# A change to a kernel

A Trainium2 kernel in Tile for eight cores. Each change is traced through the code before it is run; then its result is given, and at the end why.

## The inputs

From the reference program:

~~~python
D_MODEL = 1024
BATCH = 1
SEQ = 1024
DEPTH = 1
CHUNK = 64
Q_BLOCK = 128
A_HEADS = 8
A_HEAD_DIM = D_MODEL // 16
A_WIDTH = A_HEADS * A_HEAD_DIM
POOL_WINDOWS = (2, 4, 8, 16)
POOL_GROUPS = len(POOL_WINDOWS)
POOL_WIDTH = D_MODEL // 4
POOL_GROUP_DIM = POOL_WIDTH // POOL_GROUPS
CONV_WIDTH = D_MODEL // 4
CONV_K = 3
N_BRANCH = 3
MIX_WIDTH = A_WIDTH + POOL_WIDTH + CONV_WIDTH
D_FF = 4 * D_MODEL
RMS_EPS = 1e-6
NEG_INF = -1e30
IN_COLS = 3 * A_WIDTH + A_HEADS + POOL_WIDTH + 3 * CONV_WIDTH + N_BRANCH * D_MODEL
kernel_name = 'hybrid_fox_pool_conv_block'
_drawn_inputs = setup_float32
def setup_float32(seed: int = 0) -> dict:
    key = jax.random.key(0)
    ks = jax.random.split(key, 20)
    def nrm(k, shape, std):
        return jax.random.normal(k, shape, jnp.float32) * std
    d = D_MODEL
    branch_row_scale = jnp.concatenate([
        jnp.full((A_WIDTH,), A_WIDTH ** -0.5, jnp.float32),
        jnp.full((POOL_WIDTH,), POOL_WIDTH ** -0.5, jnp.float32),
        jnp.full((CONV_WIDTH,), CONV_WIDTH ** -0.5, jnp.float32)])
    return {
        'x': nrm(ks[0], (BATCH, SEQ, d), 1.0),
        'c': nrm(ks[1], (BATCH, d), 1.0),
        'w_ada': nrm(ks[2], (DEPTH, d, 6 * d), 0.5 * d ** -0.5),
        'b_ada': nrm(ks[3], (DEPTH, 6 * d), 0.02),
        'g_mix_pre': 1.0 + nrm(ks[4], (DEPTH, d), 0.05),
        'g_mix_post': 1.0 + nrm(ks[5], (DEPTH, d), 0.05),
        'g_ff_pre': 1.0 + nrm(ks[6], (DEPTH, d), 0.05),
        'g_ff_post': 1.0 + nrm(ks[7], (DEPTH, d), 0.05),
        'w_in': nrm(ks[8], (DEPTH, d, IN_COLS), d ** -0.5),
        'b_f': 3.0 + nrm(ks[9], (DEPTH, A_HEADS), 0.1),
        'w_pool': nrm(ks[10], (DEPTH, POOL_GROUPS, POOL_GROUP_DIM, POOL_GROUP_DIM), POOL_GROUP_DIM ** -0.5),
        'pool_scale': 1.0 + nrm(ks[11], (DEPTH, POOL_WIDTH), 0.1),
        'conv_w': nrm(ks[12], (DEPTH, CONV_K, CONV_WIDTH), CONV_K ** -0.5),
        'w_branch': nrm(ks[13], (DEPTH, MIX_WIDTH, d), 1.0) * branch_row_scale[None, :, None],
        'w_out': nrm(ks[14], (DEPTH, d, d), d ** -0.5),
        'w_ff1': nrm(ks[15], (DEPTH, d, D_FF), d ** -0.5),
        'w_ff2': nrm(ks[16], (DEPTH, D_FF, d), D_FF ** -0.5),
    }
def setup_float32(seed=0):
    import zlib
    import numpy as np
    out = dict(_drawn_inputs(seed))
    spreads = {}
    factors = {'g_mix_post': 3.491,
     'g_ff_pre': 3.494,
     'g_ff_post': 4.117,
     'b_f': 64.0,
     'pool_scale': 3.445}
    for name, (base, spread) in spreads.items():
        noise = np.random.default_rng([zlib.crc32(name.encode()), seed]).standard_normal(out[name].shape)
        drawn = base * np.exp(spread * noise) if base else spread * noise
        out[name] = __import__('jax').numpy.asarray(drawn.astype(out[name].dtype))
    for name, factor in factors.items():
        out[name] = (out[name] * factor).astype(out[name].dtype)
    return out
def setup_inputs():
    return {k: jnp.asarray(v).astype(jnp.bfloat16) for k, v in setup_float32(0).items()}
~~~

## The kernel

This version passes the check below. Lines that stand in the diff are not repeated here, as marked.

~~~python
import contextlib
import ml_dtypes
import numpy as np
import concourse.bass as bass
from concourse import mybir
from concourse.replica_groups import get_cc_xor_peer_info
BF = mybir.dt.bfloat16
F32 = mybir.dt.float32
ALU = mybir.AluOpType
ACT = mybir.ActivationFunctionType
ENG = mybir.EngineType
EPS = 1e-6
NEG = -1e30
NAT = 193
def input_shard_spec():
    cores = ("core_a", "core_b", "hbm")
    return {
        "c": (None, cores),
        "w_ada": (None, cores, None),
        "w_ff1": (None, None, "hbm"),
        "w_ff2": (None, "hbm", None),
    }
def _consts():
    bf = ml_dtypes.bfloat16
    i = np.arange(128)
    ident = np.eye(128, dtype=np.float32)
    mask_qk = np.where(i[None, :] > i[:, None], NEG, 0.0)
    mask_kq = mask_qk.T.copy()
    def shift(k):
        return (i[:, None] == i[None, :] - k).astype(np.float32), (i[:, None] == i[None, :] - k + 128).astype(np.float32)
    s1, s1x = shift(1)
    s2, s2x = shift(2)
    cb = np.concatenate([ident, mask_qk, mask_kq, s1, s2, s1x, s2x], axis=1).astype(bf)
    band = np.zeros((8, 128, 4, 128), np.float32)
    for h in range(8):
        w = (2, 4, 8, 16)[h // 2]
        d = i[None, :] - i[:, None]
        main = ((d >= 0) & (d < w)).astype(np.float32)
        cross = ((d + 128 >= 0) & (d + 128 < w)).astype(np.float32)
        band[h, :, 0] = main / w - ident
        band[h, :, 1] = cross / w
        first = main / np.minimum(i[None, :] + 1, w) - ident
        hi = first.astype(bf).astype(np.float32)
        band[h, :, 2] = hi
        band[h, :, 3] = first - hi
    cf = np.concatenate([np.triu(np.ones((128, 128), np.float32)), np.ones((128, 128), np.float32)], axis=1)
    return cb, cf, band.reshape(8, 128, 512).astype(bf)
def kernel(tc, ins, outs):
    nc = tc.nc
    G8 = [list(range(8))]
    cb_np, cf_np, band_np = _consts()
    d_cb = nc.inline_tensor(cb_np, name="c_cb")
    d_cf = nc.inline_tensor(cf_np, name="c_cf")
    d_band = nc.inline_tensor(band_np, name="c_band")
    x_d = ins["x"][0]
    w_in = ins["w_in"][0]
    w_in_v = w_in.rearrange("(t p) c -> p t c", p=128)
    w_ada = ins["w_ada"][0]
    wbr_v = ins["w_branch"][0].rearrange("(t p) c -> p t c", p=128)
    wout_v = ins["w_out"][0].rearrange("(t p) c -> p t c", p=128)
    wf1_v = ins["w_ff1"][0].rearrange("(t p) c -> p t c", p=128)
    wf2_v = ins["w_ff2"][0].rearrange("(t p) c -> p t c", p=128)
    out_d = outs[0][0]
    pe, dve, act, gp = nc.tensor, nc.vector, nc.scalar, nc.gpsimd
    with contextlib.ExitStack() as es:
        es.enter_context(nc.allow_non_contiguous_dma(reason="small parameter loads"))
        es.enter_context(nc.allow_low_precision(reason="bf16 matmul operands"))
        sb = es.enter_context(tc.sbuf_pool(name="sb", bufs=1))
        ps = es.enter_context(tc.psum_pool(name="ps", bufs=1))
        def pa(shape, dt=F32, nm="pa"):
            return ps.tile(shape, dt, name=nm, tag="a", bufs=3)
        def pq1(shape, dt=F32, nm="pq1"):
            return ps.tile(shape, dt, name=nm, tag="q", bufs=1)
        def pb(nm="pb"):
            return ps.tile([128, 1024], F32, name=nm, tag="b", bufs=2)
        free = []
        def exchange(out, in_, **kw):
            r = free.pop(0)
            inc = bc.remote_dma_broadcast_einops(out, in_, remote_sem=r, **kw)
            bc.wait_inc(r, inc, acquire=[out])
        def peer_of(arm, xor):
            p = get_cc_xor_peer_info(arm.logical, xor)
            return dict(pid=p.peer_pid, routing_id=p.peer_routing_id, dma_engine_mask=p.peer_dma_mask)
        def swap(cc, sem, out, in_):
            for arm in tc.SwitchCoreId([ENG.Pool], n=128):
                cc.remote_dma(out, in_, remote_sem=sem, **peer_of(arm, 1))
            cc.wait_inc(sem, 16, acquire=[out])
        ld = nc.sync.dma_start
        es.enter_context(tc.manual_schedule(engines={ENG.PE, ENG.Activation, ENG.DVE, ENG.Pool, ENG.SP}))
# ... lines 90 to 105 stand in the diff
            gp.dma_start(out=vrow[48 + 8 * n : 56 + 8 * n], in_=ins[nm][0].rearrange("(t c) -> t c", c=128))
# ... lines 107 to 119 stand in the diff
        for i in range(5, 8):
            ld(out=xt[:, i], in_=xv[:, i])
        bfb = sb.tile([128, 1], BF, name="bfb")
        ld(out=bfb[:], in_=ins["b_f"][:, bass.ds(pid, 1)].broadcast_to([128, 1]))
        cwr = sb.tile([128, 3, 32], BF, name="cwr")
        ld(out=cwr[:], in_=ins["conv_w"][:, :, bass.ds(pid * 32, 32)].broadcast_to([128, 3, 32]))
        wg = sb.tile([128, 3, 8, 128], BF, name="wg", tag="wg")
        ld(out=wg[:, 1], in_=w_in_v[:, :, bass.ds(pid * 128 + 2568 + 1024, 128)])
        cf = sb.tile([128, 256], F32, name="cf")
        ld(out=cf[:], in_=d_cf[:, :])
        ld(out=cb[:, 1:7].rearrange("p a b -> p (a b)"), in_=d_cb[:, 128:896])
        ld(out=wg[:, 2], in_=w_in_v[:, :, bass.ds(pid * 128 + 2568 + 2048, 128)])
        band = sb.tile([128, 4, 128], BF, name="band")
        ld(out=band[:].rearrange("p a b -> p (a b)"), in_=d_band[bass.ds(pid, 1), :, :].rearrange("o p c -> p (o c)"))
        ld(out=wg[:, 0], in_=w_in_v[:, :, bass.ds(pid * 128 + 2568, 128)])
        wpl = sb.tile([128, 2, 128], BF, name="wpl")
        dve.memset(wpl[:], 0.0)
        for g in range(4):
            q = (g % 2) * 64
            ld(out=wpl[q : q + 64, g // 2, q : q + 64], in_=ins["w_pool"][0, g])
        psc = sb.tile([128, 2], BF, name="psc")
        ld(out=psc[:], in_=ins["pool_scale"][0].rearrange("(b p) -> p b", p=128))
        for i in range(4):
            ld(out=wa2[:, i * 1024 : i * 1024 + 1024], in_=w_ada[:, 2048 + i * 1024 : 3072 + i * 1024])
        xown = sb.tile([128, 1024], BF, name="xown")
        ld(out=xown[:], in_=x_d[bass.ds(pid * 128, 128), :])
        wbr = sb.tile([128, 8, 1024], BF, name="wbr", tag="wbr")
        for t in (4, 5, 6, 7, 0, 1, 2, 3):
            ld(out=wbr[:, t], in_=wbr_v[:, t])
        wout = sb.tile([128, 8, 1024], BF, name="wout")
        for t in range(8):
            ld(out=wout[:, t], in_=wout_v[:, t])
        ev1 = sb.tile([128, 8, 16], F32, name="ev1")
        ev2 = sb.tile([128, 8, 32], F32, name="ev2")
        pcr = sb.tile([128, 2, 8, 32], BF, name="pcr")
        grcv = sb.tile([128, 8, 3, 128], BF, name="grcv")
        rcv = sb.tile([128, 8, 64], BF, name="rcv")
        bc_block = tc.collective(replica_groups=G8, shared_outs=[ev1[:], ev2[:], pcr[:], grcv[:], rcv[:]], sems=6)
        bc = bc_block.__enter__()
        free += list(bc.sems)
        ones = sb.tile([128, 128], BF, name="ones")
        dve.memset(ones[:], 1.0)
        epsc = sb.tile([128, 2], F32, name="epsc")
        dve.memset(epsc[:, 0:1], EPS)
        dve.memset(epsc[:, 1:2], 4.0 * EPS)
        eps1, eps4 = epsc[:, 0:1], epsc[:, 1:2]
        wz = sb.tile([128, 512], BF, name="wz")
        dve.memset(wz[:], 0.0)
        def warm(n):
            p = pa([128, 512], F32, "warm")
            for _ in range(n):
                pe.matmul(p[:], lhsT=ones[:], rhs=wz[:], start=True, stop=True)
        def rsqrt(out, in_, bias):
            act.activation(out, in_, ACT.Ln, scale=1.0 / 1024, bias=bias)
            act.activation(out, out, ACT.Exp, scale=-0.5)
        th = sb.tile([128, 1], F32, name="th")
        act.activation(th[:], ccol[:], ACT.Exp, scale=-1.0)
        sc = sb.tile([128, 1], BF, name="sc")
# ... lines 178 to 198 stand in the diff
        gp.memset(QT[64:128], 0.0)
        gp.memset(KT[64:128], 0.0)
        gp.memset(QT[64:67], 1.0)
        gp.memset(KT[96:98], 1.0)
        gp.memset(V[:, :, 64:65], 1.0)
        hT = sb.tile([128, 8, 1024], BF, name="hT", tag="D")
        ss = sb.tile([128, 8], F32, name="ss")
        dg = sb.tile([128, 8, 128], BF, name="dg")
        def stats(i, eng):
            sq = sb.tile([128, 1024], BF, name="sq", tag="sq" if eng is act else "sq2")
            if eng is act:
                act.activation(sq[:], xt[:, i], ACT.Square, accum_out=ss[:, i : i + 1])
            else:
# ... lines 212 to 219 stand in the diff
            dst = hT[:, t, hf * 512 : hf * 512 + 512]
            if eng is act:
                act.activation(dst, p, ACT.Identity, scale=A1[:, t : t + 1], bias=B1[:, t : t + 1])
            else:
# ... lines 224 to 239 stand in the diff
        dve.tensor_tensor(m1[:], m1[:], vT[:, 0:16], ALU.add)
        B1 = m1[:, 0:8]
        dve.scalar_tensor_tensor(A1[:], m1[:, 8:16], 1.0, vT[:, 48:56], ALU.add, ALU.mult)
        for t in range(8):
            modulate(t, 0, pbank[t], act if t % 2 else dve)
        fn = sb.tile([128, 8], F32, name="fn")
# ... lines 246 to 273 stand in the diff
                dve.tensor_copy(cu[:, i2], p[:, :, 97:129])
# ... lines 275 to 297 stand in the diff
        def gate(n, hf):
            p = pa([128, 512], F32, "pg")
# ... lines 300 to 316 stand in the diff
        cum = sb.tile([128, 8], F32, name="cum")
        c3 = sb.tile([128, 8, 3], BF, name="c3")
        dve.tensor_copy(c3[:, :, 0], pcum[:])
        dve.tensor_tensor(cum[:], pcum[:], c3[:, :, 0], ALU.subtract)
# ... lines 321 to 335 stand in the diff
        pcs = sb.tile([128, 8, 2, 32], BF, name="pcs")
        pp = pq1([128, 2, 8, 32], F32, "pp")
        pe.matmul(pp[:, 0, 1:8], lhsT=band[:, 0], rhs=up[:, 1:8], start=True, stop=False)
        pe.matmul(pp[:, 0, 1:8], lhsT=band[:, 1], rhs=up[:, 0:7], start=False, stop=True)
        pe.matmul(pp[:, 0, 0], lhsT=band[:, 2], rhs=up[:, 0], start=True, stop=False)
        pe.matmul(pp[:, 0, 0], lhsT=band[:, 3], rhs=up[:, 0], start=False, stop=True)
        pe.matmul(pp[:, 1], lhsT=ident, rhs=cuk[:, 0], start=True, stop=False)
        for k in (1, 2):
            pe.matmul(pp[:, 1, 1:8], lhsT=cb[:, 4 + k], rhs=cuk[:, k, 0:7], start=False, stop=False)
        for k in (1, 2):
            pe.matmul(pp[:, 1], lhsT=cb[:, 2 + k], rhs=cuk[:, k], start=False, stop=k == 2)
        negm = sb.tile([128, 8], F32, name="negm")
        nm2 = sb.tile([128, 8, 2], BF, name="nm2")
        def s_max(i):
            n = (i + 1) * 128
            p = pa([128, 512], F32, "pS") if i < 4 else pb("pS")
            q = slice(i * 128, i * 128 + 128)
            for c0 in range(0, n, 512):
                c1 = min(n, c0 + 512)
                pe.matmul(p[:, c0:c1], lhsT=QT[0:67, q], rhs=KT[0:67, c0:c1], start=True, stop=c1 != n)
            pe.matmul(p[:, q], lhsT=ident, rhs=mask_qk, start=False, stop=True)
            dve.tensor_reduce(negm[:, i : i + 1], p[:, 0:n], mybir.AxisListType.X, ALU.max, negate=True)
        def m_split(hf):
            sl = slice(hf * 4, hf * 4 + 4)
            dve.tensor_copy(nm2[:, sl, 0], negm[:, sl])
            dve.tensor_tensor(nm2[:, sl, 1], negm[:, sl], nm2[:, sl, 0], ALU.subtract)
        def m_rows(hf):
            p = pq1([128, 512], F32, "pm")
            for i in range(4):
                pe.matmul(p[96:98, i * 128 : (i + 1) * 128], lhsT=nm2[:, hf * 4 + i], rhs=ident, start=True, stop=True)
            act.copy(QT[96:98, hf * 512 : hf * 512 + 512], p[96:98])
        PT = sb.tile([128, 8, 1024], BF, name="PT", tag="E")
        snd = sb.tile([128, 8, 64], BF, name="snd")
        def s_exp(hf, js):
            for j in js:
                k = slice(j * 128, j * 128 + 128)
                c0 = max(j * 128, hf * 512)
                c1 = hf * 512 + 512
                p = pa([128, 512], F32, "pST")
                o = c0 - hf * 512
                diag = c0 == j * 128
                pe.matmul(p[:, o:512], lhsT=KT[0:98, k], rhs=QT[0:98, c0:c1], start=True, stop=not diag)
                if diag:
                    pe.matmul(p[:, o : o + 128], lhsT=ident, rhs=mask_kq, start=False, stop=True)
                act.activation(PT[:, j, c0:c1], p[:, o:512], ACT.Exp)
        def p_v(hf):
            po = pq1([128, 4, 65], F32, "po")
            for i in range(4):
                q = slice((hf * 4 + i) * 128, (hf * 4 + i) * 128 + 128)
                for j in range(hf * 4 + i + 1):
                    pe.matmul(po[:, i], lhsT=PT[:, j, q], rhs=V[:, j], start=j == 0, stop=j == hf * 4 + i)
            rs = sb.tile([128, 4, 1], F32, name="rs", bufs=2)
            dve.reciprocal(rs[:], po[:, :, 64:65])
            dve.tensor_tensor(snd[:, hf * 4 : hf * 4 + 4], po[:, :, 0:64], rs[:].broadcast_to([128, 4, 64]), ALU.mult)
        for i in range(4):
            s_max(i)
        m_split(0)
        act.copy(pcs[:, :, 0], pp[:, 0])
# ... lines 394 to 411 stand in the diff
        A2 = sb.tile([128, 8], F32, name="A2")
        B2 = m2[:, 8:16]
# ... lines 414 to 423 stand in the diff
        wpT = sb.tile([128, 2, 128], BF, name="wpT")
        pw = pa([128, 2, 128], BF, "pwp")
        for b_ in range(2):
# ... lines 427 to 468 stand in the diff
            p = pb("pbr")
            p4 = p[:].rearrange("p (f b r) -> p f b r", f=4, b=2)
            for df in range(4):
                fs = slice((f + df) * 128, (f + df) * 128 + 128)
                for t in range(2):
                    pe.matmul(p4[:, df, 0], lhsT=wb2[:, t, fs], rhs=brT[:, 4 + t], start=t == 0, stop=t == 1)
                for t in range(2):
# ... lines 476 to 487 stand in the diff
                fs = slice((f + df) * 128, (f + df) * 128 + 128)
                for t in range(4):
# ... lines 490 to 518 stand in the diff
        dve.tensor_scalar(dg2[:, 0], ident, r2, None, ALU.mult)
        dve.tensor_scalar(dg2[:, 1], ident, r2, rs_, ALU.mult, ALU.mult)
        h2T = sb.tile([128, 2, 8, 128], BF, name="h2T")
        yrcv = sb.tile([128, 1024], BF, name="yrcv")
        fall = sb.tile([128, 2, 8, 512], BF, name="fall", tag="wbr")
        p2p = es.enter_context(tc.collective(replica_groups=G8, shared_outs=[h2T[:, 1], yrcv[:], fall[:]], sems=6))
        for q in range(2):
            pT = pa([128, 4, 128], F32, "ph2")
            for t in range(4):
                fs = slice((q * 4 + t) * 128, (q * 4 + t) * 128 + 128)
                pe.matmul(pT[:, t], lhsT=xown[:, fs], rhs=dg2[:, 0], start=True, stop=False)
                pe.matmul(pT[:, t], lhsT=yg[:, fs], rhs=dg2[:, 1], start=False, stop=True)
            for t in range(4):
                tt = q * 4 + t
                if q:
                    dve.tensor_scalar(h2T[:, 0, tt], pT[:, t], A2[:, tt : tt + 1], B2[:, tt : tt + 1], ALU.mult, ALU.add)
                else:
                    act.activation(h2T[:, 0, tt], pT[:, t], ACT.Identity, scale=A2[:, tt : tt + 1], bias=B2[:, tt : tt + 1])
        swap(p2p, p2p.sems[0], h2T[:, 1], h2T[:, 0])
        x1 = sb.tile([128, 1024], F32, name="x1", tag="wa1")
        dve.scalar_tensor_tensor(x1[:], yg[:], rs_, xown[:], ALU.mult, ALU.add)
        hid = sb.tile([128, 2, 16, 128], BF, name="hid", tag="wa2")
        for rw in range(2):
            for c4 in range(4):
                p = pa([128, 4, 128], F32, "pf1")
                for c in range(4):
                    ch = (c4 * 4 + c) * 128
                    for t in range(8):
                        pe.matmul(p[:, c], lhsT=wf1[ch // 1024][:, t, ch % 1024 : ch % 1024 + 128], rhs=h2T[:, rw, t], start=t == 0, stop=t == 7)
                rl = sb.tile([128, 4, 128], BF, name="rl", bufs=2)
                act.activation(rl[:], p[:], ACT.Relu)
                dve.tensor_tensor(hid[:, rw, c4 * 4 : c4 * 4 + 4], rl[:], rl[:], ALU.mult)
        def ff2(p, rw, hf, more):
            for c in range(16):
                pe.matmul(p, lhsT=hid[:, rw, c], rhs=wf2[c // 8][:, c % 8, hf * 512 : hf * 512 + 512], start=c == 0, stop=c == 15 and not more)
        ysnd = sb.tile([128, 1024], BF, name="ysnd")
        for hf in range(2):
            p = pa([128, 512], F32, "py2")
            ff2(p[:], 1, hf, False)
            if hf:
                dve.tensor_copy(half(ysnd, hf), p[:])
            else:
                act.copy(half(ysnd, hf), p[:])
        swap(p2p, p2p.sems[1], yrcv[:], ysnd[:])
        s2 = sb.tile([128, 2], F32, name="s2")
        b2 = sb.tile([128, 1], F32, name="b2")
        tmp = sb.tile([128, 2, 512], BF, name="tmp")
        p2 = [pa([128, 512], F32, f"pz{hf}") for hf in range(2)]
        for hf in range(2):
            ff2(p2[hf][:], 0, hf, True)
            pe.matmul(p2[hf][:], lhsT=ident, rhs=half(yrcv, hf), start=False, stop=True)
            j1 = sb.tile([128, 512], BF, name="j1", tag="sq")
            act.activation(j1[:], p2[hf][:], ACT.Square, accum_out=s2[:, hf : hf + 1])
            if hf == 0:
                dve.tensor_scalar(b2[:], s2[:, 0:1], 1.0 / 1024, EPS, ALU.mult, ALU.add)
            dve.tensor_tensor(tmp[:, hf], p2[hf][:], half(gall[:, 1], hf), ALU.mult)
        rsqrt(s2[:, 1:2], s2[:, 1:2], b2[:])
        fin = sb.tile([128, 2, 512], BF, name="fin")
        out_v = out_d.rearrange("(r p) c -> p r c", p=128)
        for hf in range(2):
            dve.scalar_tensor_tensor(fin[:, hf], tmp[:, hf], s2[:, 1:2], half(x1, hf), ALU.mult, ALU.add)
        for arm in tc.SwitchCoreId([ENG.Pool, ENG.SP], n=128):
            rank = arm.logical % 8
            if rank == 0:
                ld(out=out_v[:, 0], in_=fin[:].rearrange("p a b -> p (a b)"))
                for die in range(2):
                    for hf in range(2):
                        rows = slice(1, 4) if die == 0 else slice(4, 8)
                        p2p.wait_inc(p2p.sems[2 + die * 2 + hf], (3 * 16, 4 * 8)[die], acquire=[fall[:, hf, rows]])
                        ld(out=out_v[:, rows, hf * 512 : hf * 512 + 512], in_=fall[:, hf, rows])
            else:
                for hf in range(2):
                    p2p.remote_dma(fall[:, hf, rank], fin[:, hf], remote_sem=p2p.sems[2 + rank // 4 * 2 + hf], **peer_of(arm, rank))
~~~

## The check

Each version is built for the chip and then run in the instruction-level simulator with its race detector on. The run must end, and the outputs must be finite and agree with the reference within bounds. A version can fail by a data race, a semaphore race, a deadlock, NaN or inf, wrong values, a read of memory that it has not written, or a refusal by the build. The simulator fills memory that was never written with NaN and refuses most reads of bytes that still belong to an earlier tile. Tile gives a tile its slot at its first write; tiles of one tag take their slots in the order in which the code first writes them, while other ready work may be reordered; a deadlock over slots is found when the kernel is built.

## Change 1, to the kernel above

~~~diff
--- before.py
+++ after.py
@@ -90,16 +90,17 @@
         act.preload_act_table_set("natural_log_exp_and_others")
         ccol = sb.tile([128, 1], BF, name="ccol")
         ld(out=ccol[:], in_=ins["c"][0].rearrange("(p o) -> p o", o=1))
+        wa1 = sb.tile([128, 2048], BF, name="wa1", tag="wa1")
+        wa2 = sb.tile([128, 4096], BF, name="wa2", tag="wa2")
+        ld(out=wa1[:, 0:1024], in_=w_ada[:, 0:1024])
+        ld(out=wa1[:, 1024:2048], in_=w_ada[:, 1024:2048])
         xt = sb.tile([128, 8, 1024], BF, name="xt", tag="B")
         xv = x_d.rearrange("(t p) c -> p t c", p=128)
         ld(out=xt[:, 0], in_=xv[:, 0])
         ld(out=xt[:, 1], in_=xv[:, 1])
-        wa1 = sb.tile([128, 2048], BF, name="wa1", tag="wa1")
-        wa2 = sb.tile([128, 4096], BF, name="wa2", tag="wa2")
-        ld(out=wa1[:, 0:1024], in_=w_ada[:, 0:1024])
-        ld(out=wa1[:, 1024:2048], in_=w_ada[:, 1024:2048])
         cb = sb.tile([128, 7, 128], BF, name="cb")
         ld(out=cb[:, 0], in_=d_cb[:, 0:128])
+        ident, mask_qk, mask_kq = cb[:, 0], cb[:, 1], cb[:, 2]
         vrow = sb.tile([80, 128], BF, name="vrow")
         gp.dma_start(out=vrow[0:48], in_=ins["b_ada"][0].rearrange("(j c) -> j c", c=128))
         for n, nm in enumerate(("g_mix_pre", "g_mix_post", "g_ff_pre", "g_ff_post")):
@@ -107,13 +108,16 @@
         ld(out=xt[:, 2], in_=xv[:, 2])
         ld(out=xt[:, 3], in_=xv[:, 3])
         pid = nc.sync.partition_id()
+        hold = sb.tile([1, 2, 64], F32, name="hold")
+        m1 = sb.tile([128, 16], F32, name="m1")
+        m1m = sb.tile([128, 16], F32, name="m1m")
+        ld(out=hold[:, 0, 0:16], in_=m1m[0:1])
         wn = sb.tile([128, 8, NAT], BF, name="wn")
         wqk = sb.tile([128, 8, 128], BF, name="wqk")
         ld(out=wn[:, :, 0:64], in_=w_in_v[:, :, bass.ds(pid * 64 + 1024, 64)])
         ld(out=wn[:, :, 64:65], in_=w_in_v[:, :, bass.ds(pid + 1536, 1)])
         for n in range(4):
             ld(out=wn[:, :, 65 + 32 * n : 97 + 32 * n], in_=w_in_v[:, :, bass.ds(pid * 32 + 1544 + 256 * n, 32)])
-        ident, mask_qk, mask_kq = cb[:, 0], cb[:, 1], cb[:, 2]
         ld(out=xt[:, 4], in_=xv[:, 4])
         ld(out=wqk[:, :, 0:64], in_=w_in_v[:, :, bass.ds(pid * 64, 64)])
         ld(out=wqk[:, :, 64:128], in_=w_in_v[:, :, bass.ds(pid * 64 + 512, 64)])
@@ -178,21 +182,18 @@
         dve.tensor_scalar(th[:], th[:], 1.0, None, ALU.add)
         dve.reciprocal(th[:], th[:])
         dve.tensor_tensor(sc[:], th[:], ccol[:], ALU.mult)
-        def mod_part(w, n, nm, every):
-            mine = sb.tile([128, n], F32, name=nm + "_m")
-            red = sb.tile([128, n], F32, name=nm)
+        def mod_part(w, n, mine, every):
             p = pq1([128, n], F32, "pmod")
             for j in range(n):
                 pe.matmul(p[:, j : j + 1], lhsT=w[:, j * 128 : j * 128 + 128], rhs=sc[:], start=True, stop=True)
             dve.tensor_copy(mine[:], p[:])
             exchange(every[:], mine[:], repeat="R p f -> S p R f")
-            return red
         warm(6)
-        m1 = mod_part(wa1, 16, "m1", ev1)
-        warm(8)
+        mod_part(wa1, 16, m1m, ev1)
         vT = sb.tile([128, 80], F32, name="vT")
         pv = pq1([128, 80], BF, "pv")
         pe.transpose(pv[:], vrow[:], ident[0:80, 0:80])
+        warm(7)
         QT = sb.tile([128, 1024], BF, name="QT", tag="qt")
         KT = sb.tile([128, 1024], BF, name="KT", tag="kt")
         V = sb.tile([128, 8, 65], BF, name="V")
@@ -212,8 +213,7 @@
                 dve.scalar_tensor_tensor(sq[:], xt[:, i], 1.0, xt[:, i], ALU.mult, ALU.mult, accum_out=ss[:, i : i + 1])
         def diag(i, n):
             rsqrt(ss[:, i : i + n], ss[:, i : i + n], eps1)
-            for k in range(i, i + n):
-                dve.tensor_scalar(dg[:, k], ident, ss[:, k : k + 1], None, ALU.mult)
+            dve.tensor_tensor(dg[:, i : i + n], ident.unsqueeze(1).broadcast_to([128, n, 128]), ss[:, i : i + n].unsqueeze(2).broadcast_to([128, n, 128]), ALU.mult)
         def normT(out, i, t):
             pe.matmul(out, lhsT=xt[:, i, t * 128 : t * 128 + 128], rhs=dg[:, i], start=True, stop=True)
         def modulate(t, hf, p, eng):
@@ -224,16 +224,15 @@
                 dve.tensor_scalar(dst, p, A1[:, t : t + 1], B1[:, t : t + 1], ALU.mult, ALU.add)
         stats(0, act)
         stats(1, dve)
-        diag(0, 2)
         dve.tensor_copy(vT[:], pv[:])
         stats(2, act)
         stats(3, dve)
-        diag(2, 2)
+        diag(0, 4)
         bb = [pb("pt0"), pb("pt1")]
         pbank = [bb[0][:, 0:512], bb[0][:, 512:1024], bb[1][:, 0:512], bb[1][:, 512:1024]]
         pbank += [pa([128, 512], F32, "pt")[:] for _ in range(3)] + [pq1([128, 512], F32, "pt")[:]]
-        for i in range(4):
-            for t in range(8):
+        for t in range(8):
+            for i in range(4):
                 normT(pbank[t][:, i * 128 : i * 128 + 128], i, t)
         A1 = sb.tile([128, 8], F32, name="A1")
         dve.tensor_reduce(m1[:], ev1[:].rearrange("p r j -> p j r"), mybir.AxisListType.X, ALU.add)
@@ -246,28 +245,31 @@
         up = sb.tile([128, 8, 32], BF, name="up")
         cu = sb.tile([128, 8, 32], F32, name="cu")
         cgb = sb.tile([128, 8, 32], F32, name="cgb")
-        def z_nat(hf):
+        def z_nat(hf, between=None):
             pn = [pb(f"pn{b}")[:].rearrange("p (i c) -> p i c", i=2) for b in range(2)]
             for t in range(8):
                 for b in range(2):
                     for i in range(2):
                         row = hf * 512 + (b * 2 + i) * 128
                         pe.matmul(pn[b][:, i, 0:NAT], lhsT=hT[:, t, row : row + 128], rhs=wn[:, t], start=t == 0, stop=t == 7)
+                if between:
+                    between(t)
             return pn
-        def z_qk(hf, between=None):
+        def z_qk(hf):
             cols = slice(hf * 512, hf * 512 + 512)
             pq = pq1([128, 512], F32, "pqk")
             for t in range(8):
                 pe.matmul(pq[:], lhsT=wqk[:, t], rhs=hT[:, t, cols], start=t == 0, stop=t == 7)
-                if between:
-                    between(t)
             act.mul(QT[0:64, cols], pq[0:64], 0.125)
             dve.tensor_copy(KT[0:64, cols], pq[64:128])
+        def z_f(hf, pn):
+            for b in range(2):
+                i2 = slice(hf * 4 + b * 2, hf * 4 + b * 2 + 2)
+                dve.tensor_scalar(fn[:, i2].unsqueeze(2), pn[b][:, :, 64:65], bfb[:], None, ALU.add)
         def z_evac(hf, pn):
             for b in range(2):
                 i2 = slice(hf * 4 + b * 2, hf * 4 + b * 2 + 2)
                 p = pn[b]
-                dve.tensor_scalar(fn[:, i2].unsqueeze(2), p[:, :, 64:65], bfb[:], None, ALU.add)
                 act.copy(V[:, i2, 0:64], p[:, :, 0:64])
                 act.copy(cgb[:, i2], p[:, :, 129:161])
                 dve.tensor_copy(up[:, i2], p[:, :, 65:97])
@@ -275,23 +277,37 @@
                 dve.tensor_tensor(cu[:, i2], cu[:, i2], p[:, :, 161:193], ALU.mult)
         for i in range(4, 8):
             stats(i, act if i % 2 else dve)
-            if i % 2:
-                diag(i - 1, 2)
+        diag(4, 4)
         pn = z_nat(0)
-        def between(t):
+        def normT1(t):
+            if t > 7:
+                return
             p = pa([128, 512], F32, "pt")
             for i in range(4, 8):
                 normT(p[:, (i - 4) * 128 : (i - 3) * 128], i, t)
             modulate(t, 1, p[:], act if t % 2 else dve)
+        z_f(0, pn)
         z_evac(0, pn)
-        z_qk(0, between)
+        z_qk(0)
+        normT1(0)
+        normT1(1)
         wf1 = [sb.tile([128, 8, 1024], BF, name=f"wf1_{n}", tag="BH"[n]) for n in range(2)]
         def load_f1(n):
             for t in range(8):
                 ld(out=wf1[n][:, t], in_=wf1_v[:, t, n * 1024 : n * 1024 + 1024])
         load_f1(0)
         load_f1(1)
-        pn = z_nat(1)
+        pn = z_nat(1, lambda t: normT1(t + 2))
+        fa = sb.tile([128, 8], F32, name="fa")
+        sp = sb.tile([128, 16], F32, name="sp")
+        dve.memset(sp[:, 8:9], 0.0)
+        z_f(1, pn)
+        act.activation(fa[:], fn[:], ACT.Abs)
+        act.activation(fa[:], fa[:], ACT.Exp, scale=-1.0)
+        act.activation(fa[:], fa[:], ACT.Ln, bias=1.0)
+        dve.tensor_scalar(fn[:], fn[:], 0.0, None, ALU.min)
+        dve.tensor_tensor(sp[:, 0:8], fa[:], fn[:], ALU.subtract)
+        dve.tensor_tensor_scan(sp[:, 9:16], sp[:, 8:9].broadcast_to([128, 7]), sp[:, 0:7], 0.0, ALU.add, ALU.add)
         z_evac(1, pn)
         z_qk(1)
         gsnd = sb.tile([128, 3, 1024], BF, name="gsnd", tag="s6")
@@ -300,17 +316,6 @@
             for t in range(8):
                 pe.matmul(p[:], lhsT=wg[:, n, t], rhs=hT[:, t, hf * 512 : hf * 512 + 512], start=t == 0, stop=t == 7)
             act.activation(gsnd[:, n, hf * 512 : hf * 512 + 512], p[:], ACT.Tanh, scale=0.5)
-        m2 = mod_part(wa2, 32, "m2", ev2)
-        fa = sb.tile([128, 8], F32, name="fa")
-        sp = sb.tile([128, 16], F32, name="sp")
-        act.activation(fa[:], fn[:], ACT.Abs)
-        act.activation(fa[:], fa[:], ACT.Exp, scale=-1.0)
-        act.activation(fa[:], fa[:], ACT.Ln, bias=1.0)
-        dve.tensor_scalar(fn[:], fn[:], 0.0, None, ALU.min)
-        dve.tensor_tensor(sp[:, 0:8], fa[:], fn[:], ALU.subtract)
-        dve.memset(sp[:, 8:9], 0.0)
-        dve.tensor_tensor_scan(sp[:, 9:16], sp[:, 8:9].broadcast_to([128, 7]), sp[:, 0:7], 0.0, ALU.add, ALU.add)
-        gate(1, 0)
         pcum = pa([128, 8], F32, "pcum")
         pe.matmul(pcum[:], lhsT=cf[:, 0:128], rhs=sp[:, 0:8], start=True, stop=False)
         pe.matmul(pcum[:], lhsT=cf[:, 128:256], rhs=sp[:, 8:16], start=False, stop=True)
@@ -321,15 +326,18 @@
         dve.tensor_copy(c3[:, :, 1], cum[:])
         dve.tensor_tensor(cum[:], cum[:], c3[:, :, 1], ALU.subtract)
         dve.tensor_copy(c3[:, :, 2], cum[:])
-        gate(1, 1)
+        gate(1, 0)
+        m2m = sb.tile([128, 32], F32, name="m2m")
+        mod_part(wa2, 32, m2m, ev2)
         for hf in range(2):
-            prow = pq1([128, 512], F32, "prow")
+            prow = (pa if hf else pq1)([128, 512], F32, "prow")
             for i in range(4):
                 pe.matmul(prow[64:67, i * 128 : (i + 1) * 128], lhsT=c3[:, hf * 4 + i], rhs=ident, start=True, stop=True)
             if hf:
                 act.copy(KT[64:67, 512:1024], prow[64:67])
             else:
                 dve.tensor_copy(KT[64:67, 0:512], prow[64:67])
+        gate(1, 1)
         cuk = sb.tile([128, 3, 8, 32], BF, name="cuk")
         for k in range(3):
             dve.tensor_tensor(cuk[:, k], cu[:], cwr[:, 2 - k : 3 - k].broadcast_to([128, 8, 32]), ALU.mult)
@@ -394,18 +402,13 @@
         dve.tensor_tensor(pcs[:, :, 1], pp[:, 1], cgb[:], ALU.mult)
         exchange(pcr[:], pcs[:], rearrange="R p S b f -> S p b R f")
         gate(2, 0)
+        m_rows(0)
         s_max(4)
-        m_rows(0)
         s_exp(0, range(0, 4))
         s_max(5)
         gate(2, 1)
         exchange(grcv[:, :, 1:3], gsnd[:, 1:3].rearrange("p b (s f) -> p b s f", s=8), rearrange="R p b S f -> S p R b f")
-        s_max(6)
-        p_v(0)
-        s_max(7)
-        m_split(1)
-        gate(0, 0)
-        m_rows(1)
+        m2 = sb.tile([128, 32], F32, name="m2")
         dve.tensor_reduce(m2[:], ev2[:].rearrange("p r j -> p j r"), mybir.AxisListType.X, ALU.add)
         dve.tensor_tensor(m2[:], m2[:], vT[:, 16:48], ALU.add)
         G12 = sb.tile([128, 2, 8], F32, name="G12")
@@ -414,10 +417,18 @@
         dve.tensor_tensor(G12[:, 0], m2[:, 0:8], vT[:, 56:64], ALU.mult)
         dve.scalar_tensor_tensor(A2[:], m2[:, 16:24], 1.0, vT[:, 64:72], ALU.add, ALU.mult)
         dve.tensor_tensor(G12[:, 1], m2[:, 24:32], vT[:, 72:80], ALU.mult)
-        dgs = sb.tile([128, 2, 8, 128], BF, name="dgs", tag="dgs")
+        dgs = sb.tile([128, 2, 8, 128], BF, name="dgs")
         for n in range(2):
             gp.tensor_tensor(dgs[:, n], ident.unsqueeze(1).broadcast_to([128, 8, 128]), G12[:, n].unsqueeze(2).broadcast_to([128, 8, 128]), ALU.mult)
-        gall = sb.tile([128, 2, 1024], BF, name="gall")
+        s_max(6)
+        p_v(0)
+        s_max(7)
+        m_split(1)
+        gate(0, 0)
+        m_rows(1)
+        gate(0, 1)
+        exchange(grcv[:, :, 0:1], gsnd[:, 0:1].rearrange("p b (s f) -> p b s f", s=8), rearrange="R p b S f -> S p R b f")
+        s_exp(1, range(0, 3))
         wb2 = sb.tile([128, 2, 1024], BF, name="wb2")
         pscf = sb.tile([128, 2], F32, name="pscf")
         dve.tensor_copy(pscf[:], psc[:])
@@ -427,42 +438,29 @@
             pe.transpose(pw[:, b_], wpl[:, b_], ident)
         for b_ in range(2):
             dve.tensor_scalar(wpT[:, b_], pw[:, b_], pscf[:, b_ : b_ + 1], None, ALU.mult)
-        s_exp(1, range(0, 3))
-        gate(0, 1)
-        s_exp(1, range(3, 8))
-        exchange(grcv[:, :, 0:1], gsnd[:, 0:1].rearrange("p b (s f) -> p b s f", s=8), rearrange="R p b S f -> S p R b f")
+        s_exp(1, range(3, 6))
         for b_ in range(2):
             p = pb("pwb")
             for hf in range(2):
                 pe.matmul(p[:, hf * 512 : hf * 512 + 512], lhsT=wpT[:, b_], rhs=wbr[:, 4 + b_, hf * 512 : hf * 512 + 512], start=True, stop=True)
             dve.tensor_copy(wb2[:, b_], p[:])
+        s_exp(1, range(6, 8))
+        brT = sb.tile([128, 8, 128], BF, name="brT")
+        pT = pa([128, 4, 128], BF, "pbT")
+        for t in range(2):
+            pe.transpose(pT[:, t], pcr[:, 0, 4 * t : 4 * t + 4].rearrange("p r f -> p (r f)"), ident)
+            pe.transpose(pT[:, 2 + t], pcr[:, 1, 4 * t : 4 * t + 4].rearrange("p r f -> p (r f)"), ident)
+        dve.tensor_copy(brT[:, 4:8], pT[:])
         p_v(1)
         exchange(rcv[:], snd[:], rearrange="R p S f -> S p R f")
-        bc_block.__exit__(None, None, None)
-        wf2 = [sb.tile([128, 8, 1024], BF, name=f"wf2_{n}", tag="DE"[n]) for n in range(2)]
-        gate_ld = sb.tile([1, 64], BF, name="gate_ld")
-        ld(out=gate_ld[:], in_=rcv[0:1, 0])
-        for n in range(2):
-            for t in range(8):
-                ld(out=wf2[n][:, t], in_=wf2_v[:, n * 8 + t])
+        gall = sb.tile([128, 2, 1024], BF, name="gall")
         for n in range(2):
             for hf in range(2):
                 p = pa([128, 512], F32, "pgall")
                 pe.matmul(p[:], lhsT=ones[:], rhs=dgs[:, n, hf * 4 : hf * 4 + 4], start=True, stop=True)
                 act.copy(gall[:, n, hf * 512 : hf * 512 + 512], p[:])
-        xg = sb.tile([128, 1024], BF, name="xg")
-        dve.tensor_tensor(xg[:], xown[:], gall[:, 0], ALU.mult)
-        sx0 = sb.tile([128, 1], F32, name="sx0")
-        junk0 = sb.tile([128, 1024], BF, name="sq", tag="sq")
-        act.activation(junk0[:], xown[:], ACT.Square, accum_out=sx0[:])
         act.preload_act_table_set("natural_log_exp_and_others")
-        brT = sb.tile([128, 8, 128], BF, name="brT", tag="kt")
-        pT = pa([128, 4, 128], BF, "pbT")
-        for t in range(2):
-            pe.transpose(pT[:, t], pcr[:, 0, 4 * t : 4 * t + 4].rearrange("p r f -> p (r f)"), ident)
-            pe.transpose(pT[:, 2 + t], pcr[:, 1, 4 * t : 4 * t + 4].rearrange("p r f -> p (r f)"), ident)
-        act.copy(brT[:, 4:8], pT[:])
-        prod = sb.tile([128, 8, 2, 128], BF, name="prod", tag="s6")
+        prod = sb.tile([128, 8, 2, 128], BF, name="prod")
         mg = sb.tile([128, 8, 128], BF, name="mg")
         m12 = sb.tile([128, 8, 128], BF, name="m12")
         for f in range(0, 8, 4):
@@ -476,12 +474,19 @@
                     pe.matmul(p4[:, df, 1], lhsT=wbr[:, 6 + t, fs], rhs=brT[:, 6 + t], start=t == 0, stop=t == 1)
             dve.scalar_tensor_tensor(prod[:, f : f + 4], grcv[:, f : f + 4, 1:3], 1.0, p4, ALU.add, ALU.mult)
             dve.tensor_tensor(m12[:, f : f + 4], prod[:, f : f + 4, 0], prod[:, f : f + 4, 1], ALU.add)
+        bc_block.__exit__(None, None, None)
+        wf2 = [sb.tile([128, 8, 1024], BF, name=f"wf2_{n}", tag="DE"[n]) for n in range(2)]
+        gate_ld = sb.tile([1, 64], BF, name="gate_ld")
+        ld(out=gate_ld[:], in_=rcv[0:1, 0])
+        for n in range(2):
+            for t in range(8):
+                ld(out=wf2[n][:, t], in_=wf2_v[:, n * 8 + t])
         pT = pa([128, 4, 128], BF, "paT")
         for t in range(4):
             pe.transpose(pT[:, t], rcv[:, 2 * t : 2 * t + 2].rearrange("p r f -> p (r f)"), ident)
         dve.tensor_copy(brT[:, 0:4], pT[:])
         pr0 = sb.tile([128, 8, 128], BF, name="pr0")
-        py = [pa([128, 512], F32, f"py{hf}") for hf in range(2)]
+        py = [pa([128, 512], F32, f"py{k}") for k in range(3)]
         for f in range(0, 8, 4):
             p = pb("pba")[:, 0:512].rearrange("p (f r) -> p f r", f=4)
             for df in range(4):
@@ -490,29 +495,33 @@
                     pe.matmul(p[:, df], lhsT=wbr[:, t, fs], rhs=brT[:, t], start=t == 0, stop=t == 3)
             dve.scalar_tensor_tensor(pr0[:, f : f + 4], grcv[:, f : f + 4, 0], 1.0, p, ALU.add, ALU.mult)
             dve.tensor_tensor(mg[:, f : f + 4], pr0[:, f : f + 4], m12[:, f : f + 4], ALU.add)
-        for hf in range(2):
+        sx0 = sb.tile([128, 1], F32, name="sx0")
+        junk0 = sb.tile([128, 1024], BF, name="sq", tag="sq")
+        act.activation(junk0[:], xown[:], ACT.Square, accum_out=sx0[:])
+        ychunks = ((0, 512), (512, 768), (768, 1024))
+        for p, (c0, c1) in zip(py, ychunks):
             for f in range(8):
-                pe.matmul(py[hf][:], lhsT=mg[:, f], rhs=wout[:, f, hf * 512 : hf * 512 + 512], start=f == 0, stop=f == 7)
+                pe.matmul(p[:, 0 : c1 - c0], lhsT=mg[:, f], rhs=wout[:, f, c0:c1], start=f == 0, stop=f == 7)
         def half(ap, hf):
             return ap[:, hf * 512 : hf * 512 + 512]
         warm(8)
         yg = sb.tile([128, 1024], BF, name="yg")
-        sy = sb.tile([128, 2, 3], F32, name="sy")
-        for hf in range(2):
+        sy = sb.tile([128, 3, 3], F32, name="sy")
+        for k, (c0, c1) in enumerate(ychunks):
+            p = py[k][:, 0 : c1 - c0]
+            dve.tensor_tensor(yg[:, c0:c1], p, gall[:, 0, c0:c1], ALU.mult)
             j1 = sb.tile([128, 512], BF, name="j1", tag="sq")
-            act.activation(j1[:], py[hf][:], ACT.Square, accum_out=sy[:, hf, 0:1])
-            dve.tensor_tensor(half(yg, hf), py[hf][:], half(gall[:, 0], hf), ALU.mult)
+            act.activation(j1[:, 0 : c1 - c0], p, ACT.Square, accum_out=sy[:, 0, k : k + 1])
             j2 = sb.tile([128, 512], BF, name="j2", tag="sq2")
-            dve.scalar_tensor_tensor(j2[:], half(yg, hf), 1.0, half(xown, hf), ALU.mult, ALU.mult, accum_out=sy[:, hf, 2:3])
+            dve.scalar_tensor_tensor(j2[:, 0 : c1 - c0], yg[:, c0:c1], 2.0, xown[:, c0:c1], ALU.mult, ALU.mult, accum_out=sy[:, 2, k : k + 1])
             j3 = sb.tile([128, 512], BF, name="j3", tag="sq")
-            act.activation(j3[:], half(yg, hf), ACT.Square, accum_out=sy[:, hf, 1:2])
+            act.activation(j3[:, 0 : c1 - c0], yg[:, c0:c1], ACT.Square, accum_out=sy[:, 1, k : k + 1])
         sv = sb.tile([128, 8], F32, name="sv")
-        ay, dy, cy, rs_, u, r2 = (sv[:, i : i + 1] for i in range(6))
-        dve.tensor_tensor(ay, sy[:, 0, 0:1], sy[:, 1, 0:1], ALU.add)
-        rsqrt(rs_, ay, eps4)
-        dve.tensor_tensor(dy, sy[:, 0, 1:2], sy[:, 1, 1:2], ALU.add)
-        dve.tensor_scalar(cy, sy[:, 0, 2:3], sy[:, 1, 2:3], 2.0, ALU.add, ALU.mult)
-        dve.tensor_scalar(u, dy, rs_, cy, ALU.mult, ALU.add)
+        s3 = sv[:, 0:3]
+        rs_, u, r2 = (sv[:, i : i + 1] for i in range(3, 6))
+        dve.tensor_reduce(s3, sy[:], mybir.AxisListType.X, ALU.add)
+        rsqrt(rs_, sv[:, 0:1], eps4)
+        dve.tensor_scalar(u, sv[:, 1:2], rs_, sv[:, 2:3], ALU.mult, ALU.add)
         dve.tensor_scalar(u, u, rs_, sx0[:], ALU.mult, ALU.add)
         rsqrt(r2, u, eps1)
         dg2 = sb.tile([128, 2, 128], BF, name="dg2")
~~~

### Trace

1. Hunks in order.
 - Head: `wa1` loads move before `xt`; the `ident` binding moves up.
 - Loads: new `hold` [1,2,64] F32, `m1` and `m1m` [128,16] F32; new SP DMA `ld(out=hold[:, 0, 0:16], in_=m1m[0:1])`.
 - `mod_part` takes `mine` from outside; warm counts change (tags q, a).
 - `diag` becomes one broadcast `tensor_tensor`; `diag(0, 4)`, `diag(4, 4)`; the `normT` loop is swapped.
 - `z_nat` gets `between`; `z_f` splits out of `z_evac`; `normT1` feeds half 1.
 - The forget chain moves before `z_evac(1)`; `mod_part(wa2, 32, m2m, ev2)` moves later; the second `prow` uses tag a.
 - `m_rows(0)`, `m2`, `dgs`, gates, `s_exp`, `brT`, `gall` move; `brT` and `prod` lose shared tags; `xg` goes.
 - `bc_block.__exit__` and the `wf2` loads move after the m12 work.
 - `py` becomes three tiles; `sy` is [128,3,3], reduced into `sv`.

2. Head moves. `ident` is a view of `cb[:, 0]`, loaded on the preceding line, so the name is bound before each use. `wa1` [128,2048] BF is loaded in two halves, 0:1024 and 1024:2048, both before `mod_part`. Closed.

3. New DMA. Who writes the 64 bytes of `m1m[0:1]`? The tile is created two lines above, with nothing between creation and `ld(out=hold[:, 0, 0:16], in_=m1m[0:1])`. The only write is `dve.tensor_copy(mine[:], p[:])` inside `mod_part(wa1, 16, m1m, ev1)`, far below: after all SP loads, the `bc_block` entry, the `sc` chain and `warm(6)`. Shapes match: 16 F32 on one partition each side, and both sides are SBUF, so the DMA is a legal form.

4. Could the dependence tracking make this DMA wait for that copy, as a delay line in the SP queue? Dependencies come from the access history of a tile as the code is traced. When this DMA is traced the history of `m1m` is empty, so there is no read-after-write edge. The later copy sees an earlier reader and gets a write-after-read edge: it waits for the DMA, the reverse of a hold. The read therefore precedes every write of `m1m` on every schedule.

5. Could those bytes have been written under another name? `m1m` has its own default tag, and a tile gets a slot only at its first write. No earlier tile of that tag exists, so nothing legitimate is there. The read finds never-written memory, or a tile without a slot. `hold` itself is read by no printed line, so the NaN reaches no output; the read itself is the fault. Might the build instead turn it into a cycle (the read needing a slot, the write waiting for the read)? That is possible, but no printed line forces it.

6. `mod_part` and PSUM tag q (one slot). `pmod` is read by the copy before `pv`; `pv` is read by `dve.tensor_copy(vT[:], pv[:])` before the fourth late `pt`. The two warms use tag a. `m1` is first written by the `tensor_reduce` of `ev1`. `m2m` is written by the copy before its exchange. Closed.

7. `diag(0, 4)`: ss 0..3 are written by `stats(0..3)` before it. Output `dg[:, 0:4]` is [128,4,128], inputs broadcast to the same shape, all SBUF from partition 0. The swapped loop writes the same 32 blocks with single-matmul groups. `diag(4, 4)` follows stats 4..7. Closed.

8. `z_nat(1, lambda t: normT1(t + 2))`: does the matmul at t read `hT[:, t, 512:]` before it is written? `normT1(0)` and `normT1(1)` come first; trip t=0 writes block 2, t=3 writes 5, t=5 writes 7, t=6 and 7 return. Trip 7 reads block 7, written at trip 5. The two tag b slots of `z_nat(0)` are last read by `z_f(0)` and `z_evac(0)`, ahead of it in code. Closed.

9. Forget chain: `z_f(0)` and `z_f(1)` fill fn 0..7 before `Abs`. `sp[:, 8:9]` is memset before the scan reads it, and 9:16 is written by the scan. Both `pcum` operands exist. Closed.

10. `prow`: trip 0 takes q after `pmod` of m2 is copied, trip 1 takes a. `pp` takes q and is read by both `pcs` writes before `m_rows(0)`, which now precedes `s_max(4)`. `negm` 0..3 are ready through `m_split(0)`. Closed.

11. Semaphores: the exchanges are ev1, ev2, pcr, grcv 1:3, grcv 0:1, rcv: six pops of `sems=6`. gate(1,0), (1,1), (2,0), (2,1) precede the grcv 1:3 send; gate(0,0), (0,1) precede grcv 0:1. The last send comes before `__exit__`, and `p2p` opens later. Closed.

12. `wf2` takes tags D and E. `PT` is last read by `p_v(1)` and `hT` by `gate(0, 1)`, both earlier. `brT[:, 4:8]` is filled after the pcr exchange and read by the m12 loop; 0:4 comes after the rcv exchange. Closed.

13. Three `py` tiles fill all three a slots, and `warm(8)` wants a fourth. It waits for `py[0]`, whose readers are the DVE multiply and ACT square. Those need only earlier matmuls and `gall`, `yg`, the j tiles; none needs warm. PE stalls but no cycle forms.

14. Statistics: row 0 is the sum of y squared, row 1 that of yg squared, row 2 twice yg·x. `tensor_reduce` on X gives s3[0..2]. u = (dy·rs + cy)·rs + sx0, the old formula. `sx0` is written by `junk0` beforehand. Chunks 512, 256, 256 cover 1024. Closed.

15. Space per partition in bytes: tags B, H, D, E and wa1, wa2 77824; early parameters 18128; wbr and wout 32768; exchange and constant tiles 11008; QT to dg 11280; up to snd 12288; dgs to dg2 27648; h2T to fin 14336. That is 205280, plus about 2.2 KB of small tiles, against about 208 KiB. It fits.

16. Weighing. The certain fault is the DMA from `m1m`, traced before the only write, with no earlier tile behind it; it sits early in the SP queue and is met before any output. A build-time cycle over the missing slot is the lesser possibility. The other rearrangements close. Forecast: a read of unwritten memory.

Verdict before the run: it reads memory that it has not written, or goes out of bounds (chance of passing: 6 in 100).

### Result

The version read memory that it had not written, or went out of bounds.

~~~text
concourse.bass_interp.WorkerFailure: Worker process crashed during simulation: 1 (exit code 1), 2 (exit code 1), 3 (exit code 1), 4 (exit code 1), 5 (exit code 1), 6 (exit code 1), 7 (exit code 1), 8 (exit code 1)
Worker 1 raised RuntimeError: Attempt to read data for sbuf tensor m1m_126 (id: 14) accessed memory that's uninitialized
(The other workers' errors are in this exception's `raised`, and on stderr.)
~~~

## Trying a fix

Steps 3 to 5 found it: `m1m_126` is `m1m`, uninitialized because `ld(out=hold[:, 0, 0:16], in_=m1m[0:1])` precedes its only write, in `mod_part(wa1, 16, m1m, ev1)`. The repair must trace that copy first; moving the load below it keeps the hold for later SP loads.

~~~diff
--- before.py
+++ after.py
@@ -112,5 +112,4 @@
         m1 = sb.tile([128, 16], F32, name="m1")
         m1m = sb.tile([128, 16], F32, name="m1m")
-        ld(out=hold[:, 0, 0:16], in_=m1m[0:1])
         wn = sb.tile([128, 8, NAT], BF, name="wn")
         wqk = sb.tile([128, 8, 128], BF, name="wqk")
@@ -191,4 +190,5 @@
         warm(6)
         mod_part(wa1, 16, m1m, ev1)
+        ld(out=hold[:, 0, 0:16], in_=m1m[0:1])
         vT = sb.tile([128, 80], F32, name="vT")
         pv = pq1([128, 80], BF, "pv")
~~~

The moved load now has an edge from the DVE copy, and that copy needs only loads ahead of it in the SP queue, so no cycle forms. No byte or semaphore is added. A risk hidden so far: `load_f1(0)` takes tag B while `normT1(2)` to `normT1(7)`, later in the text, still read `xt`. It should simply wait for those reads, which need no later SP load. A pass is likely. Chance of passing: 77 in 100.

The patched version passed the check.

The pass confirms that reading `m1m` after its copy ends the fault, and shows no deadlock from the `xt` risk; the patched version was not run on a chip. It cures the fault but gives up part of the change: `wn`, `wqk` and the other setup loads stand ahead of the hold. The try says that the hold is kept for later SP loads, but it delays none of them. The first of them writes `wf1[0]` over `xt` in tag B, so it already waits for the matmuls of `normT1(7)`. On PE these follow `z_nat(0)`, which needs `hT`, and so `m1`, `ev1` and the copy into `m1m`. The patched load is correct but does no work as a hold. Holding the setup loads would need the copy in `mod_part` traced above them.

## Why change 1 failed

The deciding rule comes from the language's dependency tracking: edges follow the access history in trace order, so a read traced before the write can never be held by it. Before the change the tile was made inside `mod_part` and written there before `exchange`, its only reader, sent it.

On a chip (not run) the early DMA would copy arbitrary bytes into `hold`, which no printed line reads, so no output would change. Only the checker objects, though the intended delay would be lost.

The trace in hindsight. Steps 3 and 4 decided it. Step 3 has two false details. It says that the tile is created two lines above the DMA; the line that creates `m1m` is the one directly above it. It also places the write "after all SP loads"; the write follows the early parameter and weight loads, but the 16 `wf1` loads, the 16 `wf2` loads and `gate_ld` are traced after it. The cause stands without either detail. The terms of step 15 do add up to 205280. The result settles the doubt of steps 5 and 16: the build found no slot cycle, and the simulator ran into the unwritten bytes. Step 8 follows `hT` but leaves out that `normT1` reads `xt` after `load_f1(0)` is traced. The patched version keeps those lines and passes, as it keeps the semaphore count, the chunk order and the `between` trips.

To carry over. When a dummy DMA is added to hold a queue until a tile is ready, check that the tile's write is traced before that DMA; otherwise the dependency runs backwards and the DMA reads what the bytes held before that write, which here was nothing written. Check too that the loads to be held are traced after it, and that they do not already wait for something later than the tile's write.
